# A change to a kernel

A Trainium2 kernel in Tile for eight cores. Each change is traced through the code before it is run; then its result is given, and at the end why.

## The inputs

From the reference program:

~~~python
D_MODEL = 1024
BATCH = 1
SEQ = 512
DEPTH = 2
GRID_W = 64
CTX_LEN = 256
ROPE_DIM = 64
ROPE_BASE = 10000.0
EPS = 1e-6
HG_HEADS = 4
HG_DIM = 128
HG_W = HG_HEADS * HG_DIM
MLA_HEADS = 4
MLA_NOPE = 128
MLA_ROPE = ROPE_DIM
MLA_V = 128
MLA_Q_RANK = 384
MLA_KV_RANK = 256
DA_HEADS = 4
DA_DIM = ROPE_DIM
DA_V = 2 * DA_DIM
RT_HEADS = 4
RT_K = ROPE_DIM
RT_V = 128
MLP_HIDDEN = 4 * D_MODEL
CHUNK = 64
Q_BLOCK = 128
ADA_STD = 0.5
N_EVEN = (DEPTH + 1) // 2
N_ODD = DEPTH // 2
A_SPLITS = (HG_W, HG_W, HG_W, HG_W, HG_W, MLA_Q_RANK, MLA_KV_RANK, MLA_ROPE)
C_SPLITS = (DA_HEADS * 2 * DA_DIM, DA_HEADS * 2 * DA_DIM, DA_HEADS * DA_V,
            RT_HEADS * RT_K, RT_HEADS * RT_K, RT_HEADS * RT_V, RT_HEADS * RT_V)
A_IN = sum(A_SPLITS)
C_IN = sum(C_SPLITS)
MIX_W = HG_W + MLA_HEADS * MLA_V
kernel_name = "hybrid_hgrn2_mla_diffattn_retnet_dit"
~~~

The reference program's inputs, by name, type and shape, before any split over the cores:

~~~text
x: bfloat16 [1, 512, 1024]
c: bfloat16 [1, 1024]
ctx: bfloat16 [1, 256, 1024]
c_ctx: bfloat16 [1024]
ada_w: bfloat16 [2, 1024, 6144]
ada_b: bfloat16 [2, 6144]
norm_w: bfloat16 [2, 2, 1024]
w_o: bfloat16 [2, 1024, 1024]
mlp_w1: bfloat16 [2, 1024, 4096]
mlp_w2: bfloat16 [2, 4096, 1024]
a_w_in: bfloat16 [1, 1024, 3264]
hg_lb: bfloat16 [1, 2, 512]
hg_norm: bfloat16 [1, 128]
mla_q_norm: bfloat16 [1, 384]
mla_kv_norm: bfloat16 [1, 256]
mla_w_uq: bfloat16 [1, 384, 768]
mla_w_ukv: bfloat16 [1, 256, 1024]
mla_qk_q: bfloat16 [1, 192]
mla_qk_k: bfloat16 [1, 192]
c_w_in: bfloat16 [1, 1024, 3072]
da_lambda: bfloat16 [1, 4, 64]
da_qk_q: bfloat16 [1, 64]
da_qk_k: bfloat16 [1, 64]
da_subln: bfloat16 [1, 128]
rt_decay: bfloat16 [1, 2, 4]
rt_norm: bfloat16 [1, 128]
~~~

## The kernel

This version passes the check below. Parts that the changes do not touch are left out, as marked.

~~~python
import math
import numpy as np
import ml_dtypes
import concourse.bass as bass
from concourse import mybir
BF = mybir.dt.bfloat16
F32 = mybir.dt.float32
F16 = mybir.dt.float16
ACT = mybir.ActivationFunctionType
ALU = mybir.AluOpType
AX = mybir.AxisListType
ALL = ("core_a", "core_b", "hbm")
GROUPS = [list(range(8))]
# ... lines 14 to 22 left out
def _tables():
    t = np.arange(128)
    lv = [64, 32, 16, 8, 4, 2, 1]
    M = np.zeros((128, 8, 128), np.float32)
    K = np.zeros((128, 8, 128), np.float32)
    for i, H in enumerate(lv):
# ... lines 29 to 40 left out
    TKr = TK.copy()
# ... lines 42 to 53 left out
    rope = np.zeros((128, 2, 6, 64), np.float32)
    for s, c in enumerate(NAT):
        if c < 2:
            rope[:, 0, s] = 1.0
        else:
            rope[:, 0, s] = cos[(c - 2) * 128:(c - 1) * 128]
            rope[:, 1, s] = sin[(c - 2) * 128:(c - 1) * 128]
    dist = np.zeros((2, 128, 6, 2, 128), np.float32)
    for d in range(2):
        for s, c in enumerate(NAT):
# ... lines 64 to 67 left out
    return mall, k2, rope.reshape(128, 768), dist.reshape(2, 128, 1536).astype(np.float16)
def kernel(tc, ins, outs):
    nc = tc.nc
    V, S, PE, G, SP = nc.vector, nc.scalar, nc.tensor, nc.gpsimd, nc.sync
# ... lines 72 to 84 left out
    h_v, d_v = ps_v // 2, ps_v % 2
    from contextlib import ExitStack
    with ExitStack() as es:
# ... lines 88 to 92 left out
        def T(shape, dt, name, tag=None):
            return sb.tile(shape, dt, name=name, tag=tag or name)
        def M(shape, dt, name, tag=None):
            return cur[0].tile(shape, dt, name=name, tag=tag or name)
        def X(shape, dt, tag, bufs=None):
            return cur[1].tile(shape, dt, name=tag, tag=tag, **({"bufs": bufs} if bufs else {}))
        def W(shape, dt, tag, bufs=None):
            return wk.tile(shape, dt, name=tag, tag=tag, **({"bufs": bufs} if bufs else {}))
        def PA(dt=F32):
            return psa.tile([128, 512 if dt == F32 else 1024], dt, name="pa", tag="pa")
        def PB(dt=F32):
            return psb.tile([128, 1024 if dt == F32 else 2048], dt, name="pb", tag="pb")
# ... lines 105 to 116 left out
        def load_ada(l, s, eng):
            pp = ps_sp if eng is SP else ps_act
            eng.dma_start(out=ada[l][s], in_=ins["ada_w"][l].rearrange("(k p) n -> p k n", p=128)[:, :, bass.ds(pp * 128 + s * 1024, 128)])
        xr = [T([128, 2, 1024], BF, f"xr{p}", f"R4{p}") for p in range(3)]
        xin = ins["x"][0].rearrange("(a b p) f -> b p a f", b=2, p=128)
        S.dma_start(out=rows[0:8, :], in_=ins["c"][0].rearrange("(k p) -> k p", p=128))
        S.dma_start(out=rows[8:16, :], in_=ins["c_ctx"][:].rearrange("(k p) -> k p", p=128))
        S.dma_start(out=idb[:], in_=t_idb[:])
        S.dma_start(out=rows[16:20, :], in_=ins["norm_w"][:].rearrange("a b f -> (a b) f"))
        load_ada(0, 1, SP)
        load_ada(0, 0, SP)
        SP.dma_start(out=rows[20:32, :], in_=ins["ada_b"][:].rearrange("l (s f) -> (l s) f", f=1024)[:, bass.ds(ps_sp * 128, 128)])
        SP.dma_start(out=xr[0][:], in_=ins["ctx"][0].rearrange("(c p) f -> p c f", p=128))
        SP.dma_start(out=xr[1][:], in_=xin[0])
        SP.dma_start(out=xr[2][:], in_=xin[1])
        awin = ins["a_w_in"][0].rearrange("(k p) n -> p k n", p=128)
        w_lat = T([128, 8, 128], BF, "w_lat", "wb")
        w_hg = T([128, 8, 512], BF, "w_hg", "wa")
        SP.dma_start(out=idf[:], in_=t_idf[:])
        def in_weights(src):
            for dst, off in ((w_lat[:], lat_off), (w_hg[:, :, 0:128], 512 + d_sp * 512 + h_sp * 128),
                             (w_hg[:, :, 128:256], 1536 + h_sp * 128), (w_hg[:, :, 256:384], h_sp * 128), (w_hg[:, :, 384:512], 2048 + h_sp * 128)):
                V.tensor_copy(dst[:, 0, 0:1], src)
                SP.dma_start(out=dst, in_=awin[:, :, bass.ds(off, 128)])
# ... lines 141 to 148 left out
        gn = M([128, 2, 192], BF, "gn")
        rope = T([128, 2, 6, 64], F32, "rope")
        def second_loads():
# ... lines 152 to 156 left out
            SP.dma_start(out=mM[:], in_=t_m[bass.ds(d_sp, 1)].rearrange("a p f -> p (a f)"))
            SP.dma_start(out=mK[:].rearrange("p a b -> p (a b)"), in_=t_k[bass.ds(d_sp, 1)].rearrange("a p f -> p (a f)"))
            SP.dma_start(out=wukv[:], in_=ins["mla_w_ukv"][0].rearrange("(k p) n -> p k n", p=128)[:, :, bass.ds(h_sp * 256, 256)])
            SP.dma_start(out=wuq[:], in_=ins["mla_w_uq"][0].rearrange("(k p) n -> p k n", p=128)[:, :, bass.ds(h_sp * 192, 192)])
            SP.dma_start(out=gn[:, 0, :], in_=ins["mla_qk_q"][0].partition_broadcast(128))
            SP.dma_start(out=gn[:, 1, :], in_=ins["mla_qk_k"][0].partition_broadcast(128))
            SP.dma_start(out=rope[:].rearrange("p a b c -> p (a b c)"), in_=t_rope[:])
# ... lines 164 to 181 left out
        def late_loads():
            load_layer(0, T)
            SP.dma_start(out=distt_s[:], in_=t_dist[bass.ds(d_sp, 1)].rearrange("a p f -> p (a f)"))
            SP.dma_start(out=lamr[:].rearrange("p a b -> p (a b)"), in_=ins["da_lambda"][0].rearrange("a b -> (a b)").partition_broadcast(128))
            SP.dma_start(out=decr[:], in_=ins["rt_decay"][0][:, bass.ds(h_sp, 1)].rearrange("a b -> (a b)").partition_broadcast(128))
            cwin = ins["c_w_in"][0].rearrange("(k p) n -> p k n", p=128)
            SP.dma_start(out=w_ckv[:, :, 0:128], in_=cwin[:, :, bass.ds(512 + h_sp * 128, 128)])
            SP.dma_start(out=w_ckv[:, :, 128:192], in_=cwin[:, :, bass.ds(1792 + h_sp * 64, 64)])
            SP.dma_start(out=w_ckv[:, :, 192:320], in_=cwin[:, :, bass.ds(1024 + h_sp * 128, 128)])
            SP.dma_start(out=w_ckv[:, :, 320:448], in_=cwin[:, :, bass.ds(2048 + h_sp * 128, 128)])
            SP.dma_start(out=w_cq[:, :, 0:128], in_=cwin[:, :, bass.ds(h_sp * 128, 128)])
            SP.dma_start(out=w_cq[:, :, 128:192], in_=cwin[:, :, bass.ds(1536 + h_sp * 64, 64)])
            SP.dma_start(out=w_cg[:], in_=cwin[:, :, bass.ds(2560 + h_sp * 128, 128)])
# ... lines 195 to 201 left out
        def rstd(o, i, n):
            S.activation(o, i, ACT.Ln, bias=epsc[:], scale=1.0 / n)
            S.activation(o, o, ACT.Exp, scale=-0.5)
        def times_sigmoid(o, x, n):
            e = W([128, n], F32, "silu_e")
            S.activation(e[:], x, ACT.Exp, scale=-1.0)
            S.activation(e[:], e[:], ACT.Ln, bias=1.0)
            S.activation(e[:], e[:], ACT.Exp, scale=-1.0)
            V.tensor_tensor(o, x, e[:], ALU.mult)
        def silu(o, src, n):
            t = W([128, n], F32, "silu_t")
            V.tensor_scalar(t[:], src, -80.0, None, ALU.max)
            times_sigmoid(o, t[:], n)
        group = {}
        def open_group(bufs, n):
# ... lines 217 to 231 stand in the diff
            bcast_all(dst, src, f"R p {ax} -> S p R {ax}")
        def a2a(dst, src):
            n = len(src.shape) - 2
            ax = " ".join("abcd"[:n])
            bcast_all(dst, src, f"R p S {ax} -> S p R {ax}", rearr=True)
        pr = PA(BF)
        PE.transpose(pr[:, 0:64], rows[:], idb[0:64, 0:64])
        cols = T([128, 64], F32, "cols")
        V.tensor_copy(cols[:], pr[:, 0:64])
# ... lines 241 to 247 left out
        def mod_raw(l, ss):
            pm = PA()
            for s in ss:
                for k in range(8):
                    PE.matmul(pm[:, 2 * s:2 * s + 2], lhsT=ada[l][s][:, k, :], rhs=scT[:].rearrange("p (v k) -> p k v", v=2)[:, k, :], start=k == 0, stop=k == 7)
            a, b = ss[0], ss[-1] + 1
            V.tensor_tensor(mod[l][:, a:b, :], pm[:, 2 * a:2 * b].rearrange("p (s v) -> p s v", v=2),
                            cols[:, 20 + 6 * l + a:20 + 6 * l + b].unsqueeze(2).to_broadcast([128, b - a, 2]), ALU.add)
        def mod_derive(l, ss):
            if 5 in ss:
                V.tensor_scalar(g2x[l][:], mod[l][:, 5, :], 16.0, None, ALU.mult)
            for i in range(2):
                if 3 * i + 1 in ss:
                    V.tensor_scalar(amul[l][:, i, :], mod[l][:, 3 * i + 1, :], 1.0, cols[:, 16 + 2 * l + i:17 + 2 * l + i], ALU.add, ALU.mult)
        def modulation(l, ss):
            mod_raw(l, ss)
            mod_derive(l, ss)
        def stream_ada1(s):
            t = T([128, 8, 128], BF, f"ada1_{s}", f"adas{s % 2}")
            ada[1][s] = t[:]
            load_ada(1, s, SP)
            mod_raw(1, [s])
            mod_derive(1, [s])
        g2x = [T([128, 2], F32, f"g2x{l}") for l in range(2)]
        modg = T([128, 8, 4], F32, "modg")
        open_group([modg[:]], 1)
        modulation(0, [0, 1])
# ... lines 275 to 282 stand in the diff
            gens, active = list(gens), []
            while gens or active:
                while gens and len(active) < width:
                    active.append(gens.pop(0))
                for g in list(active):
                    try:
                        next(g)
                    except StopIteration:
                        active.remove(g)
        xo = [T([128, 256], F32, f"xo{p}") for p in range(3)]
        xT = [T([128, 8, 256], BF, f"xT{p}", f"R3{p}") for p in range(3)]
        XH = [T([128, 8, 256], F16, f"XH{p}", f"R1{p}") for p in range(3)]
        rs0 = M([128, 6], F32, "rs0")
        Rb = M([128, 768], F32, "Rb")
        for p in range(3):
# ... lines 298 to 300 left out
            for hf in range(2):
                px = PA(BF)
# ... lines 303 to 305 left out
                V.tensor_copy(xT[p][:, 4 * hf:4 * hf + 4, :].rearrange("p a b -> p (a b)"), px[:])
            V.tensor_copy(xo[p][:], xT[p][:, bass.ds(ps_v, 1), :].rearrange("p a b -> p (a b)"))
        rstd(rs0[:], rs0[:], 1024)
        for p in range(3):
            pR = PA()
            for c in range(2):
                PE.matmul(pR[:, c * 128:c * 128 + 128], lhsT=rs0[:, 2 * p + c:2 * p + c + 1].to_broadcast([128, 128]), rhs=idf[:], start=True, stop=True)
            S.copy(Rb[:, p * 256:p * 256 + 256], pR[:, 0:256])
        whl = [W([128, 2, 8, 128], F16, "w2s") for v in range(2)]
        def lat_weights(v):
            for k in range(8):
                S.activation(whl[v][:, 0, k, :], w_lat[:, k, :], ACT.Copy, scale=modg[:, k, v:v + 1])
                V.scalar_tensor_tensor(whl[v][:, 1, k, :], w_lat[:, k, :], modg[:, k, v:v + 1], whl[v][:, 0, k, :], ALU.mult, ALU.subtract)
# ... lines 319 to 344 stand in the diff
        V.tensor_scalar(sub_s[:], cols2[:, 7:8], 1.0 - lam_init, None, ALU.mult)
        latg = M([128, 1], F32, "latg")
        V.tensor_copy(latg[:], cols2[:, bass.ds(lat_gi, 1)])
        blg = M([128, 2], F32, "blg")
        V.tensor_scalar(blg[:], bcol[:, 0, :], latg[:], None, ALU.mult)
        def silu_b(o, src, R, i, v, n):
            t = W([128, n], F32, "silu_t")
            V.tensor_tensor(t[:], src, R, ALU.mult)
            V.tensor_scalar(t[:], t[:], bcol[:, i, v:v + 1], -80.0, ALU.add, ALU.max)
            yield
            times_sigmoid(o, t[:], n)
        def stat_send(p, xoa, sgt):
            sq = W([128, 256], BF, "nsq", 2)
            S.activation(sq[:], xoa, ACT.Square)
            pq = PA()
            for c in range(2):
                PE.matmul(pq[:, c:c + 1], lhsT=sq[:, c * 128:c * 128 + 128], rhs=ones_c[:], start=True, stop=True)
# ... lines 362 to 369 stand in the diff
            pR = PA()
            for c in range(2):
                PE.matmul(pR[:, c * 128:c * 128 + 128], lhsT=tot[:, c:c + 1].to_broadcast([128, 128]), rhs=idf[:], start=True, stop=True)
            xn = W([128, 256], F32, "nxn", 3)
            V.tensor_tensor(xn[:], pR[:, 0:256], xoa, ALU.mult)
            return xn
        def norm_out(xn, l, i, p, hdst):
# ... lines 377 to 384 stand in the diff
            for b in range(2):
                for a in range(2):
                    o = a * 32 + b * 16
# ... lines 388 to 399 stand in the diff
        orx = [M([128, 8, 128], F16, f"orx{p}") for p in range(3)]
        open_group([t[:] for t in LH + LL + LSQ + orx], 12)
        qT = M([128, 768], F16, "hqT")
        kT = M([128, 768], F16, "hkT")
        kN = M([128, 6, 128], F16, "hkN")
        gN = M([128, 6, 128], F16, "hgN")
        vN = M([128, 6, 128], F16, "hvN")
        gT = M([128, 3, 256], F16, "hgT")
        def lat_lane(p):
            v = 1 if p == 0 else 0
            pl = PA()
            for i in range(2):
                for k in range(8):
                    PE.matmul(pl[:, 0:256], lhsT=whl[v][:, i, k, :], rhs=xT[p][:, k, :], start=i + k == 0, stop=i * k == 7)
            t = X([128, 256], F32, "kk2")
            V.tensor_tensor(t[:], pl[:, 0:256], Rb[:, p * 256:p * 256 + 256], ALU.mult)
            yield
            sq = W([128, 256], BF, "nsq", 2)
            S.activation(sq[:], t[:], ACT.Square, bias=bcol[:, 0, v:v + 1])
# ... lines 419 to 434 stand in the diff
            for c in range(2):
                pz = PA()
                for k in range(8):
                    PE.matmul(pz[:, 0:256], lhsT=XH[p][:, k, c * 128:c * 128 + 128], rhs=w_hg[:, k, 0:256], start=k == 0, stop=k == 7)
                r = rs0[:, 2 * p + c:2 * p + c + 1]
                V.scalar_tensor_tensor(zt[:, c, :], pz[:, 0:128], r, bzv[:, v, 0:128], ALU.mult, ALU.add)
                V.scalar_tensor_tensor(vN[:, 2 * p + c, :], pz[:, 128:256], r, bzv[:, v, 128:256], ALU.mult, ALU.add)
            yield
# ... lines 443 to 446 left out
            S.activation(az[:], az[:], ACT.Exp, scale=-1.0)
# ... lines 448 to 450 left out
            yield
# ... lines 452 to 454 left out
            yield
            pk = PA(F16)
            for c in range(2):
                PE.transpose(pk[:, c * 128:c * 128 + 128], kN[:, 2 * p + c, :], idh[:])
            S.copy(kT[:, p * 256:p * 256 + 256], pk[:, 0:256])
        def hgq_lane(p):
            v = 1 if p == 0 else 0
            pq = PA()
            for k in range(8):
                PE.matmul(pq[:, 0:256], lhsT=w_hg[:, k, 256:384], rhs=XH[p][:, k, :], start=k == 0, stop=k == 7)
            yield from silu_b(qT[:, p * 256:p * 256 + 256], pq[:, 0:256], Rb[:, p * 256:p * 256 + 256], 1, v, 256)
        def gate_lane(p):
            v = 1 if p == 0 else 0
            pg = PA()
            for k in range(8):
                PE.matmul(pg[:, 0:256], lhsT=w_hg[:, k, 384:512], rhs=XH[p][:, k, :], start=k == 0, stop=k == 7)
            yield from silu_b(gT[:, p, :], pg[:, 0:256], Rb[:, p * 256:p * 256 + 256], 2, v, 256)
# ... lines 472 to 475 left out
        def hgc_lane(p):
            s0, sl = 2 * p, slice(2 * p, 2 * p + 2)
            ex = W([128, 2, 8, 128], F16, "w2s")
            for c in range(2):
                pe = PB()
                for b in range(2):
                    PE.matmul(pe[:, b * 512:b * 512 + 512], lhsT=gN[:, s0 + c, :], rhs=mM[:, b * 512:b * 512 + 512], start=True, stop=True)
                S.activation(ex[:, c].rearrange("p a b -> p (a b)"), pe[:], ACT.Exp)
            pt = PA()
            for c in range(2):
                PE.matmul(pt[:, c * 128:c * 128 + 128], lhsT=mM[:, 1024:1152], rhs=gN[:, s0 + c, :], start=True, stop=True)
                PE.matmul(pt[:, 256 + c:257 + c], lhsT=gN[:, s0 + c, :], rhs=mM[:, 1152:1153], start=True, stop=True)
            et = X([128, 2, 128], F16, "et", 2)
            S.activation(et[:].rearrange("p a b -> p (a b)"), pt[:, 0:256], ACT.Exp)
            S.activation(DEC[:, sl], pt[:, 256:258], ACT.Exp)
            yield
            q2 = qT[:, s0 * 128:s0 * 128 + 256].rearrange("p (c t) -> p c t", c=2)
            k2_ = kT[:, s0 * 128:s0 * 128 + 256].rearrange("p (c t) -> p c t", c=2)
            qd = X([128, 2, 7, 128], F16, "qd", 2)
            kh = X([128, 2, 128], F16, "kh", 2)
            for c in range(2):
                V.tensor_tensor(qd[:, c], ex[:, c, 0:7, :], q2[:, c].unsqueeze(1).to_broadcast([128, 7, 128]), ALU.mult)
                V.tensor_tensor(ex[:, c, 0:7, :], ex[:, c, 0:7, :], k2_[:, c].unsqueeze(1).to_broadcast([128, 7, 128]), ALU.mult)
            V.tensor_tensor(kh[:], et[:], kN[:, sl, :], ALU.mult)
            V.tensor_tensor(QH[:, sl, :], ex[:, :, 7, :], q2, ALU.mult)
            yield
            AMp[p] = T([128, 2, 8, 128], F16, f"AM{p}", f"R3{p}")
            for c in range(2):
                pc = PB()
                for l in range(8):
                    lt, rt = (ex[:, c, l, :], qd[:, c, l, :]) if l < 7 else (k2_[:, c], q2[:, c])
                    PE.matmul(pc[:, l * 128:l * 128 + 128], lhsT=lt, rhs=rt, start=True, stop=True)
                V.tensor_tensor(AMp[p][:, c].rearrange("p a b -> p (a b)"), pc[:], mK[:].rearrange("p a b -> p (a b)"), ALU.mult)
            pv = PA()
            for c in range(2):
                PE.matmul(pv[:, c * 128:c * 128 + 128], lhsT=kh[:, c, :], rhs=vN[:, s0 + c, :], start=True, stop=True)
            S.copy(KV[:, sl, :].rearrange("p a b -> p (a b)"), pv[:, 0:256])
        SIN = M([128, 6, 128], F16, "SIN")
        state = [None]
        def hg_states(i0, i1):
# ... lines 516 to 520 left out
            for i in range(i0, i1):
                st = state[0]
                a, b = A_[i], B_[i]
                idx = d_v * (b - a) + a if b >= a else a - d_v * (a - b)
                V.tensor_copy(SIN[:, bass.ds(idx, 1), :].rearrange("p a b -> p (a b)"), st[:])
                if i < 5:
                    state[0] = X([128, 128], F32, "st")
                    V.scalar_tensor_tensor(state[0][:], st[:], DEC[:, bass.ds(idx, 1)], KV[:, bass.ds(idx, 1), :].rearrange("p a b -> p (a b)"), ALU.mult, ALU.add)
        YG = [None] * 3
        Y = [T([128, 2, 128], F16, f"Y{p}") for p in range(3)]
        def hg_send(p):
            po = PA()
            for c in range(2):
                s = 2 * p + c
                o = po[:, c * 128:c * 128 + 128]
                for l in range(8):
                    PE.matmul(o, lhsT=vN[:, s, :], rhs=AMp[p][:, c, l, :], start=l == 0, stop=False)
                PE.matmul(o, lhsT=SIN[:, s, :], rhs=QH[:, s, :], start=False, stop=True)
            ox = W([128, 4, 2, 128], F16, "hid")
            po_ = po[:, 0:256].rearrange("p (a b) -> p a b", a=2)
            V.tensor_copy(ox[:, 0], po_)
# ... lines 542 to 549 stand in the diff
            sq = X([128, 128], BF, "osq")
            S.activation(sq[:], of[:], ACT.Square)
            yield
            pn = PA()
            PE.matmul(pn[:, 0:128], lhsT=ones_m[:], rhs=sq[:], start=True, stop=True)
            R = X([128, 128], F32, "oR")
            rstd(R[:], pn[:, 0:128], 128)
            yield
            V.scalar_tensor_tensor(of[:], of[:], cols2[:, 6:7], R[:], ALU.mult, ALU.mult)
            V.tensor_tensor(Y[p][:, 0, :], of[:], gT[:, p, bass.ds(d_v * 128, 128)], ALU.mult)
        def rope_apply(dst, x, tc_, ts_, n, w, tag):
            t2 = X([128, n, w], F32, tag + "2")
            V.tensor_tensor(dst, x, tc_, ALU.mult)
            xs = x.rearrange("p n (a b c) -> p n a b c", b=2, c=16)
            t2s = t2[:].rearrange("p n (a b c) -> p n a b c", b=2, c=16)
            tss = ts_.rearrange("p n (a b c) -> p n a b c", b=2, c=16)
            for b in range(2):
                V.tensor_tensor(t2s[:, :, :, b, :], xs[:, :, :, 1 - b, :], tss[:, :, :, b, :], ALU.mult)
            V.tensor_tensor(dst, dst, t2[:], ALU.add)
        LT = M([128, 6, 2], F32, "LT")
        LTo = M([128, 3], F32, "LTo")
        mkT = M([128, 2, 768], F16, "mkT")
        mkR = M([128, 768], F16, "mkR")
        mkL = M([64, 768], F16, "mkL")
# ... lines 574 to 579 stand in the diff
            V.tensor_scalar(LT[:, sl, 0], LT[:, sl, 0], 256.0 / 384.0, None, ALU.mult)
            rstd(LT[:, sl, :], LT[:, sl, :], 256)
            pk = PB()
            for c in range(2):
                lc = slice(c * 128, c * 128 + 128)
                o = pk[:, c * 512:c * 512 + 512]
                for i, L in enumerate((LH[p], LL[p])):
                    for k in range(2):
                        PE.matmul(o[:, 0:256], lhsT=L[:, 3 + k, lc], rhs=wukv[:, k, :], start=i + k == 0, stop=i + k == 2)
                for i, L in enumerate((LH[p], LL[p])):
                    PE.matmul(o[:, 256:320], lhsT=L[64:128, 5, lc], rhs=idh[64:128, 64:128], start=i == 0, stop=i == 1)
            kv = X([128, 2, 320], F32, "kvs")
            S.copy(kv[:], pk[:].rearrange("p (c n) -> p c n", c=2)[:, :, 0:320])
            sk = LT[:, sl, 1]
            yield
# ... lines 595 to 602 left out
            rope_apply(rr[:], kv[:, :, 256:320], mk_c[:, sl, :], mk_s[:, sl, :], 2, 64, "kr")
            yield
# ... lines 605 to 607 left out
            for c in range(2):
                S.activation(mV[:, 2 * p + c, :], kv[:, c, 128:256], ACT.Copy, scale=sk[:, c:c + 1])
            yield
            V.tensor_tensor(s2[:, :, 1], s2[:, :, 0], sk, ALU.mult)
            kf = X([128, 2, 192], F32, "kkf")
            for c in range(2):
                V.scalar_tensor_tensor(kf[:, c, 0:128], kv[:, c, 0:128], s2[:, c, 1:2], gn[:, 1, 0:128], ALU.mult, ALU.mult)
            V.tensor_tensor(kf[:, :, 128:192], rr[:], s2[:, :, 0].unsqueeze(2).to_broadcast([128, 2, 64]), ALU.mult)
            kk = X([128, 2, 2, 192], F16, "kk")
            S.copy(kk[:, :, 0, :], kf[:])
            k2_ = X([128, 2, 128], F16, "kk2")
            S.copy(k2_[:].rearrange("p n (a b) -> p n a b", a=2), kf[:, :, 128:192].unsqueeze(2).to_broadcast([128, 2, 2, 64]))
            yield
            V.tensor_tensor(kk[:, :, 1, :], kf[:], kk[:, :, 0, :], ALU.subtract)
            pt = PA(F16)
# ... lines 623 to 628 left out
            S.copy(mkT[:, :, cs], pt[:, 0:512].rearrange("p (a b) -> p a b", a=2))
            S.copy(mkR[:, cs], pt[:, 512:768])
            S.copy(mkL[:, cs], pt[0:64, 768:1024])
        def mq_lane():
            V.tensor_copy(LTo[:].unsqueeze(2), LT[:, :, 0].rearrange("p (a b) -> p a b", b=2)[:, :, bass.ds(d_v, 1)])
            qs = X([128, 3, 192], F32, "kvs")
            for p in range(3):
                LO = X([128, 2, 3, 128], F16, "LO", 1)
                for i, L in enumerate((LH[p], LL[p])):
                    S.copy(LO[:, i], L[:, 0:3, bass.ds(d_a * 128, 128)])
                pq = PA()
                for i in range(2):
                    for k in range(3):
                        PE.matmul(pq[:, 0:192], lhsT=LO[:, i, k, :], rhs=wuq[:, k, :], start=i + k == 0, stop=i + k == 3)
                V.tensor_copy(qs[:, p, :], pq[:, 0:192])
                yield
            s2 = X([128, 2, 3], F32, "qs2")
            for p in range(3):
                j_ = X([128, 192], F32, "ksq", 1)
                S.activation(j_[:], qs[:, p, :], ACT.Square, accum_out=s2[:, 0, p:p + 1])
            rr = X([128, 3, 64], F32, "krq", 1)
            rope_apply(rr[:], qs[:, :, 128:192], mq_c[:], mq_s[:], 3, 64, "kr")
            yield
            V.tensor_tensor(s2[:, 0], s2[:, 0], LTo[:], ALU.mult)
            V.tensor_tensor(s2[:, 0], s2[:, 0], LTo[:], ALU.mult)
            rstd(s2[:, 0], s2[:, 0], 192)
            yield
            V.tensor_tensor(s2[:, 1], s2[:, 0], LTo[:], ALU.mult)
            kf = X([128, 3, 192], F32, "kkf")
            for p in range(3):
                V.scalar_tensor_tensor(kf[:, p, 0:128], qs[:, p, 0:128], s2[:, 1, p:p + 1], gn[:, 0, 0:128], ALU.mult, ALU.mult)
            V.tensor_tensor(kf[:, :, 128:192], rr[:], s2[:, 1].unsqueeze(2).to_broadcast([128, 3, 64]), ALU.mult)
            kk = X([128, 3, 3, 128], F16, "kk")
            S.copy(kk[:, :, 0, :], kf[:, :, 0:128])
            S.copy(kk[:, :, 2, 0:64], kf[:, :, 128:192])
            yield
            V.tensor_tensor(kk[:, :, 1, :], kf[:, :, 0:128], kk[:, :, 0, :], ALU.subtract)
            V.tensor_tensor(kk[:, :, 2, 64:128], kf[:, :, 128:192], kk[:, :, 2, 0:64], ALU.subtract)
            pt = PB(F16)
            for p in range(3):
                for i in range(3):
                    PE.transpose(pt[:, (p * 3 + i) * 128:(p * 3 + i) * 128 + 128], kk[:, p, i, :], idh[:])
            S.copy(mqA[:].rearrange("p a b c -> p (a b c)"), pt[:, 0:1152])
        smbufs = [2]
        def softmax(ps, n, scale):
            m = X([128, 1], F32, "smm", 4)
            V.tensor_reduce(m[:], ps[:, 0:n], AX.X, ALU.max)
            V.tensor_scalar(m[:], m[:], -scale, None, ALU.mult)
            P = X([128, 768], F16, "qd", smbufs[0])
            r = X([128, 1], F32, "smr", 4)
            S.activation(P[:, 0:n], ps[:, 0:n], ACT.Exp, bias=m[:], scale=scale, accum_out=r[:])
            V.reciprocal(r[:], r[:])
            return P, r
        def pv(po, P, ns, vt):
            pt = PA(F16)
# ... lines 684 to 690 left out
        def att_lane(p):
            n = 256 if p == 0 else 768
            ps = PB()
            for a in range(0, n, 512):
                b = min(n, a + 512)
                terms = [(mqA[:, p, 0, :], mkT[:, 0, a:b]), (mqA[:, p, 0, :], mkT[:, 1, a:b]), (mqA[:, p, 1, :], mkT[:, 0, a:b]),
                         (mqA[:, p, 2, :], mkR[:, a:b]), (mqA[0:64, p, 2, :], mkL[:, a:b])]
                for i, (lt, rt) in enumerate(terms):
                    PE.matmul(ps[:, a:b], lhsT=lt, rhs=rt, start=i == 0, stop=i == 4)
            P, r = softmax(ps, n, msc)
            yield
            S.activation(P[:, 0:n], P[:, 0:n], ACT.Copy, scale=r[:])
            yield
# ... lines 704 to 716 stand in the diff
        YG = [T([128, 8, 2, 128], F16, f"YG{p}", f"R1{p}") for p in range(3)]
        Hm = [T([128, 8, 256], F16, f"Hm{p}", f"R2{p}") for p in range(3)]
        RV = [T([128, 8, 256], F16, f"RV{p}", f"R3{p}") for p in range(3)]
        H1 = [T([128, 8, 256], F16, f"H1{p}", f"R4{p}") for p in range(3)]
        nsg = [T([128, 8, 2], F32, f"nsg{i}") for i in range(6)]
        open_group([t[:] for t in YG + Hm + RV + H1 + nsg], 18)
# ... lines 723 to 734 stand in the diff
                PE.matmul(po[:, 0:256], lhsT=wo[l][:, k, :], rhs=yv[:, k % 4, :, k // 4, :], start=k == 0, stop=k == 7)
            V.scalar_tensor_tensor(xo[p][:], po[:, 0:256], mod[l][:, 2, v:v + 1], xo[p][:], ALU.mult, ALU.add)
# ... lines 737 to 742 stand in the diff
                for mm in range(2):
                    mt = 2 * m + mm
                    for k in range(8):
                        PE.matmul(ph[:, mm * 256:mm * 256 + 256], lhsT=w1[l][:, k, mt * 128:mt * 128 + 128], rhs=H2[:, k, :], start=k == 0, stop=k == 7)
                rl = W([128, 512], F16, "rl")
                S.activation(rl[:], ph[:], ACT.Relu, scale=0.25)
                V.tensor_tensor(hid[:, 2 * m:2 * m + 2, :].rearrange("p a b -> p (a b)"), rl[:], rl[:], ALU.mult)
            if l == 0:
                load_next(p, hid)
            src = W([128, 8, 256], F16, "w2s")
            for f in range(4):
                pf = PA()
                for ff in range(2):
                    ft = 2 * f + ff
                    for k in range(4):
                        PE.matmul(pf[:, ff * 256:ff * 256 + 256], lhsT=w2[l][:, k, ft * 128:ft * 128 + 128], rhs=hid[:, k, :], start=k == 0, stop=k == 3)
                dst = src[:, 2 * f:2 * f + 2, :].rearrange("p a b -> p (a b)")
                if f % 2:
# ... lines 761 to 768 stand in the diff
            V.scalar_tensor_tensor(xo[p][:], pr_[:, 0:256], g2x[l][:, v:v + 1], xo[p][:], ALU.mult, ALU.add)
        def layer0_tail(p):
            yield from proj_mlp(0, p, YG[p], Hm[p], RV[p], nsg[p])
            xn = yield from stat_send(p, xo[p][:], nsg[3 + p])
            norm_out(xn, 1, 0, p, H1[p])
        mx = ExitStack()
        smbufs[0] = 4
        cur[0] = mx.enter_context(tc.sbuf_pool(name="m1", bufs=1))
        cur[1] = mx.enter_context(tc.sbuf_pool(name="x1", bufs=2))
        wos[1], w1s[1], w2s_[1] = M([128, 8, 128], BF, "wo1"), M([128, 8, 512], BF, "w1_1"), M([128, 4, 1024], BF, "w2_1")
        def load_next(p, src):
            t, name = ((wos, "w_o"), (w1s, "mlp_w1"), (w2s_, "mlp_w2"))[p]
            V.tensor_copy(t[1][:, 0, 0:1], src[:, 0, 0:1])
            SP.dma_start(out=t[1][:], in_=ins[name][1].rearrange("(k p) n -> p k n", p=128))
        def interleave(gens, order):
            for i in order:
                next(gens[i], None)
        tails = [layer0_tail(p) for p in range(3)]
        interleave(tails, [0, 1, 0, 2, 1, 0, 2, 1, 0, 2])
        interleave(tails, [0, 1, 1, 2, 2])
        close_group()
# ... lines 790 to 804 stand in the diff
        V.tensor_reduce(lamv[:], lp[:], AX.X, ALU.add)
        S.activation(lamv[:], lamv[:], ACT.Exp)
        nlam = M([128, 1], F32, "nlam")
        V.tensor_tensor(nlam[:], lamv[:, 1:2], lamv[:, 0:1], ALU.subtract)
        V.tensor_scalar(nlam[:], nlam[:], lam_init, None, ALU.subtract)
        lg = M([128, 2], F32, "lg")
        l1 = M([128, 2], F32, "l1")
        S.activation(l1[:], decr[:], ACT.Abs)
        S.activation(l1[:], l1[:], ACT.Exp, scale=-1.0)
# ... lines 814 to 821 left out
        for s in range(6):
            e1 = W([128, 256], F32, "silu_e")
            e2 = W([128, 256], F32, "silu_t")
            if s < 2:
                S.activation(e1[:], dv_[:, s, :], ACT.Exp, scale=lg[:, 0:1])
                S.activation(e2[:], dv_[:, s, :], ACT.Exp, scale=nlg[:], bias=c768[:])
            else:
                for e, sg, op, col in ((e1, 1.0, ALU.is_ge, 0), (e2, -1.0, ALU.is_le, 1)):
                    t0 = W([128, 256], F32, "nxn", 3)
                    V.tensor_scalar(t0[:], dv_[:, s, :], sg, 0.0, ALU.mult, ALU.max)
                    S.activation(t0[:], t0[:], ACT.Exp, scale=lg[:, col:col + 1])
# ... lines 833 to 841 left out
        def qk_side(x, n, tc_, ts_, dstT, dstR, tag):
# ... lines 843 to 849 left out
            rope_apply(t[:], x, tc_, ts_, n, 192, tag + "r")
            kk = X([128, n, 192], F16, tag + "kk")
            V.tensor_tensor(kk[:].rearrange("p n (a b) -> p n a b", a=3), t[:].rearrange("p n (a b) -> p n a b", a=3),
                            rs[:].unsqueeze(3).to_broadcast([128, n, 3, 64]), ALU.mult)
            pt = PA(F16)
            for c in range(n):
                PE.transpose(pt[:, c * 128:c * 128 + 128], kk[:, c, 0:128], idh[:])
                PE.transpose(pt[0:64, 256 + c * 128:384 + c * 128], kk[:, c, 128:192], idh[:])
# ... lines 858 to 863 stand in the diff
                    PE.matmul(pk[:, c * 512:c * 512 + 448], lhsT=H1[p][:, k, c * 128:c * 128 + 128], rhs=w_ckv[:, k, :], start=k == 0, stop=k == 7)
            kv = pk[:].rearrange("p (c n) -> p c n", c=2)
            S.copy(cV[:, 2 * p:2 * p + 2, :], kv[:, :, 192:448])
            qk_side(kv[:, :, 0:192], 2, ck_c[:, 2 * p:2 * p + 2, :], ck_s[:, 2 * p:2 * p + 2, :],
                    dkT[:, p * 256:p * 256 + 256], rkT[:, p * 256:p * 256 + 256], "ck")
            if p:
                V.tensor_copy(Ho[:, :, p - 1, :], H1[p][:, :, bass.ds(d_v * 128, 128)])
                pq = PA()
                for k in range(8):
                    PE.matmul(pq[:, 0:192], lhsT=Ho[:, k, p - 1, :], rhs=w_cq[:, k, :], start=k == 0, stop=k == 7)
                qk_side(pq[:, 0:192].unsqueeze(1), 1, cq_c[:, p - 1:p, :], cq_s[:, p - 1:p, :], dqT[:, p - 1, :], rqT[:, p - 1, :], "cq")
        pg = PA()
# ... lines 876 to 878 left out
        Y1 = [M([128, 2, 128], F16, f"Y1{q}") for q in range(2)]
        YH = [T([128, 8, 2, 128], F16, f"YH{q}", f"R1{q}") for q in range(2)]
        Hm1 = [T([128, 8, 256], F16, f"Hn{q}", f"R2{q}") for q in range(2)]
        RV1 = [T([128, 8, 256], F16, f"RW{q}", f"R3{q}") for q in range(2)]
        fg = [T([128, 8, 2, 128], BF, f"fg{q}", f"R4{q}") for q in range(2)]
        nsg1 = [T([128, 8, 2], F32, f"nsh{i}") for i in range(2)]
        open_group([t[:] for t in YH + Hm1 + RV1 + fg + nsg1], 10)
        AR = M([128, 6, 256], F16, "AR")
        for s2 in range(3):
            pr_ = PA()
# ... lines 889 to 892 left out
        pro = PA()
        for s in range(6):
            PE.matmul(pro[:, 0:256], lhsT=cV[:, s, 128:256], rhs=AR[:, s, :], start=s == 0, stop=s == 5)
        def head_norm(dst, src, n, gcol, gate, tag):
            sq = X([128, n], BF, tag + "q")
            S.activation(sq[:], src, ACT.Square)
            pn = PA()
# ... lines 900 to 902 left out
            if gate is not None:
                V.tensor_tensor(R[:], R[:], gate, ALU.mult)
            V.scalar_tensor_tensor(dst, src, gcol, R[:], ALU.mult, ALU.mult)
        yr = M([128, 256], F16, "yr")
        head_norm(yr[:], pro[:, 0:256], 256, cols2[:, 8:9], rg[:].rearrange("p a b -> p (a b)"), "rn")
        for q in range(2):
            Ps = []
            for c in range(2):
                ps = PB()
                for a, b in ((0, 512), (512, 768)):
                    PE.matmul(ps[:, a:b], lhsT=dqT[64 * c:64 * c + 64, q, :], rhs=dkT[64 * c:64 * c + 64, a:b], start=True, stop=True)
                Ps.append(softmax(ps, 768, 0.125))
            (P0, r0), (P1, r1) = Ps
            V.tensor_tensor(r1[:], r1[:], nlam[:], ALU.mult)
            V.tensor_scalar(P0[:], P0[:], r0[:], None, ALU.mult)
            V.scalar_tensor_tensor(P0[:], P1[:], r1[:], P0[:], ALU.mult, ALU.add)
            po = PA()
# ... lines 920 to 926 stand in the diff
            xb = W([128, 256], F16, "xb")
            V.tensor_copy(xb[:], xo[p][:])
            pt = PA(F16)
            for c in range(2):
# ... lines 931 to 940 stand in the diff
~~~

## The check

Each version is built for the chip and then run in the instruction-level simulator with its race detector on. The run must end, and the outputs must be finite and agree with the reference within bounds. A version can fail by a data race, a semaphore race, a deadlock, NaN or inf, wrong values, a read of memory that it has not written, or a refusal by the build. The simulator fills memory that was never written with NaN and refuses most reads of bytes that still belong to an earlier tile. Tile gives a tile its slot at its first write; tiles of one tag take their slots in the order in which the code first writes them, while other ready work may be reordered; a deadlock over slots is found when the kernel is built. The race detector takes semaphore waits and drains, with what follows from them, as order. Queue order serves between TensorE's matmuls and transposes, except in the row-tile case below; on another engine it does not order a compute instruction's write after an earlier compute instruction's read, whatever the distance. It also counts as data races, when nothing orders them, two engines on one PSUM bank and 32-partition quadrant, reads included; two matmuls from different row tiles of one tiling mode into one bank and quadrant; and two Pool instructions in which different Q7 cores both read or both write the same 16 partitions, the cores being counted from each operand's start partition. A wait on an engine's compute instruction covers its earlier compute instructions. Most reads of SBUF or PSUM bytes last written under another tensor's name are refused, padding included.

## Change 1, to the kernel above

~~~diff
--- before.py
+++ after.py
@@ -217,15 +217,26 @@
             group["cm"] = tc.collective(replica_groups=GROUPS, shared_outs=bufs, sems=n)
             group["cc"] = group["cm"].__enter__()
             group["i"] = 0
+            group["open"] = []
+        def arrive(dst):
+            for e in list(group["open"]):
+                if e[0] is dst:
+                    e[1].wait_inc(e[2], e[3], acquire=[dst[:]], expected_ns=e[4])
+                    group["open"].remove(e)
         def close_group():
+            for e in list(group["open"]):
+                arrive(e[0])
             group["cm"].__exit__(None, None, None)
-        def bcast_all(dst, src, pat, rearr=False):
-            cc = group["cc"]
+        def bcast_all(tile, src, pat, rearr=False):
+            cc, dst = group["cc"], tile[:]
             r = cc.sems[group["i"]]
             group["i"] += 1
             kw = {"rearrange": pat} if rearr else {"repeat": pat}
             inc = cc.remote_dma_broadcast_einops(dst, src, remote_sem=r, **kw)
-            cc.wait_inc(r, inc, acquire=[dst])
+            n = 1
+            for d in dst.shape:
+                n *= d
+            group["open"].append((tile, cc, r, inc, 1500 + n * 2 // 330))
         def ag(dst, src):
             n = len(src.shape) - 1
             ax = " ".join("abcd"[:n])
@@ -275,8 +286,9 @@
         mods = T([128, 4], F32, "mods")
         V.tensor_copy(mods[:, 0:2], amul[0][:, 0, :])
         V.tensor_copy(mods[:, 2:4], mod[0][:, 0, :])
-        ag(modg[:], mods[:])
+        ag(modg, mods[:])
         close_group()
+        sh16 = T([128, 8, 2], F16, "sh16")
         in_weights(mods[:, 0:1])
         second_loads()
         def lanes(gens, width):
@@ -319,26 +331,27 @@
         def scale_x(p):
             v = 1 if p == 0 else 0
             for k in range(8):
-                V.tensor_scalar(XH[p][:, k, :], xT[p][:, k, :], modg[:, k, v:v + 1], None, ALU.mult)
+                if k % 4 == 3:
+                    S.activation(XH[p][:, k, :], xT[p][:, k, :], ACT.Copy, scale=modg[:, k, v:v + 1])
+                else:
+                    V.tensor_scalar(XH[p][:, k, :], xT[p][:, k, :], modg[:, k, v:v + 1], None, ALU.mult)
+        V.tensor_copy(sh16[:], modg[:, :, 2:4])
         lat_weights(1)
-        scale_x(0)
         lat_weights(0)
-        scale_x(1)
-        scale_x(2)
-        sh16 = T([128, 8, 2], F16, "sh16")
-        V.tensor_copy(sh16[:], modg[:, :, 2:4])
         bzv = M([128, 2, 256], F32, "bzv")
-        for v in range(2):
-            pb = PA()
-            for k in range(8):
-                PE.matmul(pb[:, 0:256], lhsT=sh16[:, k, v:v + 1].to_broadcast([128, 128]), rhs=w_hg[:, k, 0:256], start=k == 0, stop=k == 7)
-            V.tensor_copy(bzv[:, v, :], pb[:, 0:256])
+        def shift_zv():
+            for v in range(2):
+                pb = PA()
+                for k in range(8):
+                    PE.matmul(pb[:, 0:256], lhsT=sh16[:, k, v:v + 1].to_broadcast([128, 128]), rhs=w_hg[:, k, 0:256], start=k == 0, stop=k == 7)
+                S.copy(bzv[:, v, :], pb[:, 0:256])
         bcol = M([128, 3, 2], F32, "bcol")
-        for i, ws in enumerate((w_lat[:], w_hg[:, :, 256:384], w_hg[:, :, 384:512])):
+        def shift_col(i, ws):
             pb = PA()
             for k in range(8):
                 PE.matmul(pb[:, 0:2], lhsT=ws[:, k, :], rhs=sh16[:, k, :], start=k == 0, stop=k == 7)
             V.tensor_copy(bcol[:, i, :], pb[:, 0:2])
+        shift_col(0, w_lat[:])
         pr2 = PA(BF)
         PE.transpose(pr2[:, 0:32], rows2[:], idb[0:32, 0:32])
         V.tensor_copy(cols2[:], pr2[:, 0:32])
@@ -362,8 +375,9 @@
             ss = W([128, 2], F32, "nss", 3)
             V.tensor_copy(ss[:], pq[:, 0:2])
             sg = sgt
-            ag(sg[:], ss[:])
-            yield
+            ag(sg, ss[:])
+            yield
+            arrive(sg)
             tot = W([128, 2], F32, "ntot", 3)
             V.tensor_reduce(tot[:], sg[:].rearrange("p r c -> p c r"), AX.X, ALU.add)
             rstd(tot[:], tot[:], 1024)
@@ -377,8 +391,7 @@
             v = 1 if p == 0 else 0
             hm = W([128, 256], F16, "nhm", 2)
             V.tensor_scalar(hm[:], xn[:], amul[l][:, i, v:v + 1], mod[l][:, 3 * i, v:v + 1], ALU.mult, ALU.add)
-            ag(hdst[:], hm[:])
-        modulation(0, [2, 3, 4, 5])
+            ag(hdst, hm[:])
         def rope_tab(dst_c, dst_s, cc, ssn, g, ns):
             V.tensor_tensor(dst_c, cc, g.unsqueeze(1).to_broadcast([128, ns, 64]), ALU.mult)
             gs = g.rearrange("p (a b c) -> p a b c", a=2, b=2)
@@ -388,12 +401,13 @@
                     V.tensor_tensor(dst_s[:, :, o:o + 16], ssn[:, :, o:o + 16],
                                     gs[:, a, 1 - b, :].unsqueeze(1).to_broadcast([128, ns, 16]), ALU.mult)
         ropo = T([128, 2, 3, 64], F32, "ropo")
-        for p in range(3):
-            V.tensor_copy(ropo[:, :, p, :], rope[:, :, bass.ds(d_v + 2 * p, 1), :].rearrange("p a b c -> p a (b c)"))
         mk_c = M([128, 6, 64], F32, "mk_c"); mk_s = M([128, 6, 64], F32, "mk_s")
         mq_c = M([128, 3, 64], F32, "mq_c"); mq_s = M([128, 3, 64], F32, "mq_s")
-        rope_tab(mk_c[:], mk_s[:], rope[:, 0], rope[:, 1], gn[:, 1, 128:192], 6)
-        rope_tab(mq_c[:], mq_s[:], ropo[:, 0], ropo[:, 1], gn[:, 0, 128:192], 3)
+        def rope_tables():
+            for p in range(3):
+                V.tensor_copy(ropo[:, :, p, :], rope[:, :, bass.ds(d_v + 2 * p, 1), :].rearrange("p a b c -> p a (b c)"))
+            rope_tab(mk_c[:], mk_s[:], rope[:, 0], rope[:, 1], gn[:, 1, 128:192], 6)
+            rope_tab(mq_c[:], mq_s[:], ropo[:, 0], ropo[:, 1], gn[:, 0, 128:192], 3)
         LH = [T([128, 8, 256], F16, f"LH{p}", f"R4{p}") for p in range(3)]
         LL = [T([128, 8, 256], F16, f"LL{p}", f"R2{p}") for p in range(3)]
         LSQ = [M([128, 8, 2], F32, f"LSQ{p}") for p in range(3)]
@@ -419,16 +433,16 @@
             lm = X([128, 2, 256], F16, "kk")
             S.activation(lm[:, 0, :], t[:], ACT.Identity, scale=latg[:], bias=blg[:, v:v + 1])
             V.tensor_scalar(t[:], t[:], latg[:], blg[:, v:v + 1], ALU.mult, ALU.add)
-            ag(LH[p][:], lm[:, 0, :])
+            ag(LH[p], lm[:, 0, :])
             yield
             V.tensor_tensor(lm[:, 1, :], t[:], lm[:, 0, :], ALU.subtract)
-            ag(LL[p][:], lm[:, 1, :])
+            ag(LL[p], lm[:, 1, :])
             pq = PA()
             for c in range(2):
                 PE.matmul(pq[:, c:c + 1], lhsT=sq[:, c * 128:c * 128 + 128], rhs=ones_c[:], start=True, stop=True)
             lsqm = X([128, 2], F32, "lsqm")
             V.tensor_copy(lsqm[:], pq[:, 0:2])
-            ag(LSQ[p][:], lsqm[:])
+            ag(LSQ[p], lsqm[:])
         def hgp_lane(p):
             v = 1 if p == 0 else 0
             zt = X([128, 2, 128], F32, "kvs")
@@ -542,8 +556,9 @@
             for q in (1, 2):
                 S.copy(ox[:, q], po_)
             V.tensor_copy(ox[:, 3], ox[:, 0])
-            a2a(orx[p][:], ox[:].rearrange("p a b c -> p (a b) c"))
+            a2a(orx[p], ox[:].rearrange("p a b c -> p (a b) c"))
         def hg_out(p):
+            arrive(orx[p])
             of = X([128, 128], F32, "of")
             V.tensor_tensor(of[:], orx[p][:, bass.ds(h_v * 2, 1), :].rearrange("p a b -> p (a b)"),
                             orx[p][:, bass.ds(h_v * 2 + 1, 1), :].rearrange("p a b -> p (a b)"), ALU.add)
@@ -574,6 +589,8 @@
         mV = M([128, 6, 128], F16, "mV")
         mqA = M([128, 3, 3, 128], F16, "mqA")
         def mk_lane(p):
+            for t_ in (LSQ[p], LH[p], LL[p]):
+                arrive(t_)
             sl = slice(2 * p, 2 * p + 2)
             V.tensor_reduce(LT[:, sl, 0], LSQ[p][:, 0:3, :].rearrange("p r c -> p c r"), AX.X, ALU.add)
             V.tensor_reduce(LT[:, sl, 1], LSQ[p][:, 3:5, :].rearrange("p r c -> p c r"), AX.X, ALU.add)
@@ -704,13 +721,22 @@
             po = PA()
             pv(po[:, 0:128], P, n // 128, mV)
             S.copy(Y[p][:, 1, :], po[:, 0:128])
-        lanes([f(p) for p in range(3) for f in (lat_lane, hgp_lane, hgq_lane)], 4)
-        lanes([gate_lane(0), hgc_lane(0), gate_lane(1), hgc_lane(1), gate_lane(2), hgc_lane(2)], 3)
+        lanes([lat_lane(p) for p in range(3)], 2)
+        scale_x(0)
+        shift_zv()
+        scale_x(1)
+        shift_col(1, w_hg[:, :, 256:384])
+        scale_x(2)
+        shift_col(2, w_hg[:, :, 384:512])
+        lanes([f(p) for p in range(3) for f in (hgp_lane, hgq_lane, gate_lane)], 3)
+        rope_tables()
+        lanes([hgc_lane(0), mk_lane(0), hgc_lane(1), mk_lane(1), hgc_lane(2), mk_lane(2)], 3)
+        modulation(0, [2, 3, 4, 5])
         hg_states(0, 6)
         for p in range(3):
             hg_send(p)
+        lanes([mq_lane()], 1)
         close_group()
-        lanes([mk_lane(0), mk_lane(1), mk_lane(2), mq_lane()], 4)
         for s_ in range(6):
             stream_ada1(s_)
         late_loads()
@@ -723,12 +749,13 @@
         def y_lane(p):
             yield from att_lane(p)
             yield from hg_out(p)
-            ag(YG[p][:], Y[p][:])
+            ag(YG[p], Y[p][:])
         lanes([y_lane(p) for p in range(3)], 3)
         mx.close()
         def proj_mlp(l, p, yg, H2, rv, sgt):
             wo, w1, w2 = wos, w1s, w2s_
             v = 1 if p == 0 else 0
+            arrive(yg)
             po = PA()
             yv = yg[:].rearrange("p (h f) w t -> p h f w t", f=2)
             for k in range(8):
@@ -737,6 +764,7 @@
             xn = yield from stat_send(p, xo[p][:], sgt)
             norm_out(xn, l, 1, p, H2)
             yield
+            arrive(H2)
             hid = W([128, 4, 256], F16, "hid")
             for m in range(2):
                 ph = PA()
@@ -761,8 +789,9 @@
                     S.copy(dst, pf[:])
                 else:
                     V.tensor_copy(dst, pf[:])
-            a2a(rv[:], src[:])
-            yield
+            a2a(rv, src[:])
+            yield
+            arrive(rv)
             pr_ = PA()
             for r in range(8):
                 PE.matmul(pr_[:, 0:256], lhsT=idh[:], rhs=rv[:, r, :], start=r == 0, stop=r == 7)
@@ -790,15 +819,15 @@
         ck_c = M([128, 6, 192], F32, "ck_c"); ck_s = M([128, 6, 192], F32, "ck_s")
         cq_c = M([128, 2, 192], F32, "cq_c"); cq_s = M([128, 2, 192], F32, "cq_s")
         rope_tab(ck_c[:, :, 0:64], ck_s[:, :, 0:64], rope[:, 0], rope[:, 1], gr[:, 1, :], 6)
-        G.tensor_copy(ck_c[:, :, 64:128], ck_c[:, :, 0:64])
-        G.tensor_copy(ck_s[:, :, 64:128], ck_s[:, :, 0:64])
+        V.tensor_copy(ck_c[:, :, 64:128], ck_c[:, :, 0:64])
+        V.tensor_copy(ck_s[:, :, 64:128], ck_s[:, :, 0:64])
         V.tensor_scalar(ck_c[:, :, 128:192], rope[:, 0], 0.125, None, ALU.mult)
         V.tensor_scalar(ck_s[:, :, 128:192], rope[:, 1], 0.125, None, ALU.mult)
         rope_tab(cq_c[:, :, 0:64], cq_s[:, :, 0:64], ropo[:, 0, 1:3], ropo[:, 1, 1:3], gr[:, 0, :], 2)
-        G.tensor_copy(cq_c[:, :, 64:128], cq_c[:, :, 0:64])
-        G.tensor_copy(cq_s[:, :, 64:128], cq_s[:, :, 0:64])
-        G.tensor_copy(cq_c[:, :, 128:192], ropo[:, 0, 1:3])
-        G.tensor_copy(cq_s[:, :, 128:192], ropo[:, 1, 1:3])
+        V.tensor_copy(cq_c[:, :, 64:128], cq_c[:, :, 0:64])
+        V.tensor_copy(cq_s[:, :, 64:128], cq_s[:, :, 0:64])
+        V.tensor_copy(cq_c[:, :, 128:192], ropo[:, 0, 1:3])
+        V.tensor_copy(cq_s[:, :, 128:192], ropo[:, 1, 1:3])
         lp = M([128, 2, 64], F32, "lp")
         lamv = M([128, 2], F32, "lamv")
         V.tensor_tensor(lp[:], lamr[:].rearrange("p (a b) c -> p a b c", b=2)[:, :, 0, :], lamr[:].rearrange("p (a b) c -> p a b c", b=2)[:, :, 1, :], ALU.mult)
@@ -858,6 +887,7 @@
             S.copy(dstT, pt[:, 0:n * 128])
             V.tensor_copy(dstR, pt[0:64, 256:256 + n * 128])
         for p in range(3):
+            arrive(H1[p])
             pk = PB()
             for c in range(2):
                 for k in range(8):
@@ -920,7 +950,7 @@
             pv(po[:, 0:128], P0, 6, cV[:, :, 0:128])
             head_norm(Y1[q][:, 0, :], po[:, 0:128], 128, sub_s[:], None, "dn")
             V.tensor_copy(Y1[q][:, 1, :], yr[:, q * 128:q * 128 + 128])
-            ag(YH[q][:], Y1[q][:])
+            ag(YH[q], Y1[q][:])
         def layer1_tail(q):
             p = q + 1
             yield from proj_mlp(1, p, YH[q], Hm1[q], RV1[q], nsg1[q])
@@ -931,10 +961,12 @@
                 PE.transpose(pt[:, c * 128:c * 128 + 128], xb[:, c * 128:c * 128 + 128], idh[:])
             xt = W([128, 2, 128], BF, "xt")
             V.tensor_copy(xt[:].rearrange("p a b -> p (a b)"), pt[:, 0:256])
-            ag(fg[q][:], xt[:])
+            ag(fg[q], xt[:])
+            yield
+            arrive(fg[q])
             for c in range(2):
                 r0 = (2 * c + q) * 128
                 (SP if c else S).dma_start(out=out[0, r0:r0 + 128, :].rearrange("t (r f) -> t r f", r=8), in_=fg[q][:, :, c, :])
-        interleave([layer1_tail(q) for q in range(2)], [0, 1, 0, 1, 0, 1, 0, 1])
+        interleave([layer1_tail(q) for q in range(2)], [0, 1] * 5)
         close_group()
         mx.close()
~~~

### Trace

1. Hunks in order.
 - Group helpers: `group["open"]`, `arrive`, a draining `close_group`, and `bcast_all` that takes a tile and records its wait.
 - `ag(modg, ...)`; `sh16` allocated earlier.
 - `scale_x` puts k=3,7 on ScalarE; shift sums become `shift_zv` and `shift_col`.
 - `stat_send` and `norm_out` pass tiles; an `arrive(sg)` is added; `modulation(0,[2..5])` leaves this place.
 - `rope_tables` becomes a function.
 - `LH`, `LL`, `LSQ`, `orx` are passed as tiles; arrivals go into `mk_lane` and `hg_out`.
 - Lanes are regrouped; `mq_lane` moves before `close_group`.
 - `proj_mlp` gets three arrivals; GpSimd copies become VectorE copies; `H1` arrives in the c loop; `layer1_tail` gains a yield; its order becomes `[0, 1] * 5`.

2. Is every received tile awaited before its first read?
 - `modg`: sent, then `close_group()` arrives it, before `V.tensor_copy(sh16[:], modg[:, :, 2:4])` and the weights.
 - `LSQ/LH/LL[p]`: first read in `mk_lane(p)`, after `for t_ in (LSQ[p], LH[p], LL[p]): arrive(t_)`. `mq_lane` reads all three p and is traced after every `mk_lane`.
 - `orx`: `hg_send` runs in the group; `close_group()` arrives all three. The later `arrive(orx[p])` finds a fresh list and does nothing, harmlessly.
 - `YG/YH`: `arrive(yg)` precedes the output matmul. `H2`, `rv`, `sg` and `fg` each have their arrival ahead of the reader.
 - `H1`: sent at the end of `layer0_tail`; the `close_group()` after the tails arrives it.
 No received tile is left unawaited.

3. Does `arrive` find the right entry? It tests `e[0] is dst`; callers pass the same list elements (`sg = sgt` is `nsg[p]`). The loop iterates a copy while removing. In `close_group` every entry is arrived before `__exit__`, so the semaphores carry no pending wait out. `ag` and `a2a` use only `src.shape` for the pattern, so a tile as `dst` is enough; the middle of `ag` is left out. The call adds `expected_ns`, an integer: for `YG`, dst.shape [128,8,2,128], n=262144 and 1500+524288//330=3088. Whether the builder's method takes that keyword is not visible in the printed lines.

4. Semaphore counts. Second group: `LH`, `LL`, `LSQ` give 9 and `orx` 3, against 12. Third: 3 each of YG, Hm, RV, H1 plus 6 nsg, 18. Fourth: 2 of each of five, 10. Each send takes its own `cc.sems[i]`, so a late wait cannot be met by another tile's increment.

5. Do the generators run to their ends? `layer0_tail` has yields in the first `stat_send`, after `norm_out`, after `a2a`, and in the second `stat_send`: four, so five nexts. The first order gives lane 0 four, lanes 1 and 2 three each; `[0,1,1,2,2]` brings all to five. `layer1_tail` has three from `proj_mlp` and one after `ag(fg[q], ...)`; `[0, 1] * 5` gives five each, so the output DMAs are emitted. That count closes exactly.

6. Could early waits hang? Waits are issued later than their sends in each core's program, and all cores run the same order. For the lats, `lat_lane` p=0..2 complete before any `mk_lane`. In the tails, lane 0's `arrive(sg)` follows its own send by one trip. A send never depends on a later arrival.

7. Slots with the new lanes.
 - `lanes([lat_lane...], 2)`: three parts each; lanes 0 and 1 end on trip 3, lane 2 starts on trip 4. `nsq` (2) holds two across yields.
 - hgp/hgq/gate width 3: trip 1 has hgp0, hgq0, gate0, so two `silu_t` tiles live across the yield. The old line ran gate0, hgc0, gate1 on trip 1, also two `silu_t` tiles live, first written before either was read by `times_sigmoid`; that version built, so at least two slots exist. Trip 3 adds hgp1 and hgq1; hgp0 (three printed yields) ends on trip 4. Trip 5 has hgp1, gate1, hgp2. Trip 7 has hgp2, hgq2, gate2, two again. At most two `kvs` tiles are live.
 - hgc/mk width 3: trip 1 is hgc0, mk0, hgc1, two `ex` in `w2s` and two `qd`. hgc0 and hgc1 end on trip 3. Trip 4 is mk0, mk1, hgc2; `ex` for p=2 is first written after p=0's last read. `w2s` already held two as `whl`, and those are last read in `lat_lane`. With four printed yields mk0 ends on trip 5 and mk2 starts on trip 6: two mk lanes live, while the old line ran three with mq.
 Apart from `et` and `kh`, which have two slots each, no tag needs more live tiles than before.

8. The R tags. `XH` (R1) is now written by `scale_x` after the lat lanes and last read in hgq/gate, before `YG` opens. `xT` (R3) is read by lat lanes and `scale_x`, all traced before `AMp[p]` takes R3. `LH` (R4) follows `xr`; `H1` opens after `mq_lane` and `close_group`. Release always precedes the next first write in program order.

9. Moved reads.
 - `bcol[:, 0, :]` is written by `shift_col(0, w_lat[:])` before `blg` and `lat_lane`; columns 1 and 2 before hgq and gate. `bzv` is written by `shift_zv()` before `hgp_lane`.
 - `mk_c/mk_s` by `rope_tables()` before the mk lanes; `mq_c` before `mq_lane`. `ropo` is read later in layer 1 too.
 - `mod[0][:, 2:6]`, `g2x[0]`, `amul[0][:, 1]` are now written after hgc; the first printed readers are in `proj_mlp`, later still. Where `ada[0][2..5]` get their slots is left out.
 - `LT` is complete for all p when `mq_lane` copies it.
 - `mkT` and `mqA` precede `att_lane`.

10. Operand legality. `S.activation(XH..., xT..., ACT.Copy, scale=modg[...])` is SBUF to SBUF with a per-partition scale. `S.copy(bzv, pb)` reads PSUM in fp32; the Trainium skill's PSUM page lets ScalarE read it. The VectorE copies in layer 1 read SBUF, and the Pool accesses disappear, so no core-mapping question is added. VectorE and ScalarE both writing parts of `XH[p]` touch disjoint k.

11. Pool lifetimes. `orx` and `LSQ` live in the pool that `mx.close()` ends; an `arrive` of each is traced before that. `Y` is in the long-lived pool, so its pending sends are safe across that close. `sh16` only moves; space does not grow.

12. Weighing. No printed line leaves a read unawaited, a generator unfinished or a tag oversubscribed. The riskiest new access is the `LH/LL` read in `mq_lane`, now inside the group; the arrival loop at the head of `mk_lane` closes it. Residual doubt is the `expected_ns` keyword and unseen slot lines. Forecast: it passes.

Verdict before the run: it passes the check (chance of passing: 80 in 100).

### Result

The version passed the check.

## Why change 1 passed

A near version failed with a data race:

~~~text
concourse.bass_interp.WorkerRaceCondition: Worker process crashed during simulation: 3 (exit code 1), 5 (exit code 1), 6 (exit code 1)
Worker 3 raised bass_rust.RaceCondition: Multi-core race on fg0_2420: prior op issued by core 2, current op issued by core 2 (detected on core 2)
READ(fg0_2420) without proper synchronization with prior op WRITE(fg0_2420) that updates collective_9_88 to 36, but this READ only waited on collective_9_88 >= 32. The current op is SDMA packets on HWDGE queue of SP (qSPDynamicHW) engines 0,1,2,3,4,5,6,7,8,9,10,11,12,13,14,15 (#52 on engine 0).
[cut]
~~~

From that version to this one:

~~~diff
--- before.py
+++ after.py
@@ -963,8 +963,10 @@
             V.tensor_copy(xt[:].rearrange("p a b -> p (a b)"), pt[:, 0:256])
             ag(fg[q], xt[:])
+            yield
+            arrive(fg[q])
             for c in range(2):
                 r0 = (2 * c + q) * 128
                 (SP if c else S).dma_start(out=out[0, r0:r0 + 128, :].rearrange("t (r f) -> t r f", r=8), in_=fg[q][:, :, c, :])
-        interleave([layer1_tail(q) for q in range(2)], [0, 1, 0, 1, 0, 1, 0, 1])
+        interleave([layer1_tail(q) for q in range(2)], [0, 1] * 5)
         close_group()
         mx.close()
~~~

The rule, a settled fact from the tools' source: by default `cc.wait_inc` executes nothing. It only declares a coming count, and this core's later accesses to the `acquire=` buffers wait for it. The old `bcast_all` made that declaration at once with each send. The change defers it into `arrive`, so every reader now needs an `arrive` traced ahead of it.

The easiest place to lose this is the last tile, `fg[q]`, whose only readers are the output DMAs. The near version lacks `yield` and `arrive(fg[q])` between `ag(fg[q], xt[:])` and `dma_start`. There only `close_group()` declared the count, after those reads had been traced.

Its message fits: an SP DMA reads `fg0` having waited for `collective_9_88 >= 32`, while the write raises it to 36. The SP queue carries the `c = 1` arm of `(SP if c else S)`. The 32 is likely left from an earlier use of the same semaphore.

Here `arrive(fg[q])` declares the count first. Its new `yield` makes four in `layer1_tail`, hence five `next` calls, and `[0, 1] * 5` gives each lane five, so the DMAs are emitted. The other received tiles have their `arrive`, or a `close_group()`, ahead of the first read.

On a chip. No chip run of this version is shown, and a pass in the simulator leaves that open.

The trace in hindsight. The forecast was right. Step 2 decided it, listing an arrival ahead of each reader, `fg` included; step 5's count of five trips per lane holds.

Step 1 is false in "`H1` arrives in the c loop": `arrive(H1[p])` stands in `for p in range(3)`, before `for c`. Step 3 is false in "the middle of `ag` is left out": the hunk ends at its `ax` line and the kernel resumes at its `bcast_all` call, so all of it is printed.

Step 7 infers two `silu_t` slots from the earlier build and counts yields in `hgp_lane` and `mk_lane` past left-out lines; step 9 leaves the slots of `ada[0]` open. The `silu_t` inference does not hold: Tile may reorder other ready work, so the reads of one lane's tile can come ahead of the next tile's first write, and a build does not prove two slots. Step 7 is also false in placing two `qd` on trip 1: `hgc_lane` makes `qd` after its first `yield`, so both are first written on trip 2. Steps 3 and 6 treat an `arrive` as a wait that has been served or could hang; it only declares a count, which may still be outstanding when the group exits. The result settles that the slots suffice and that the `expected_ns` keyword is accepted, not how many slots there are.

To carry over. When a wait declared with each send is deferred to a separate call, list every received tile and check that the declaration is traced before its first reader, output DMAs included; where a yield is added to a generator, recount the `next` calls that drive it.
